# A change to a kernel

A Trainium2 kernel in raw Bass for eight cores. Each change is traced through the code before it is run; then its result is given, and at the end why.

## The inputs

From the reference program:

~~~python
D_MODEL = 1024
BATCH = 1
SEQ = 2048
DEPTH = 1
CHUNK = 64
N_MIXERS = 4
EXPAND = 2
D_INNER = EXPAND * D_MODEL
EPS = 1e-6
CONV_K = 31
FOX_HEAD_DIM = 128
FOX_HEADS = D_INNER // FOX_HEAD_DIM
QUERY_BLOCK = 128
GLA_HEADS = 4
GLA_KEY_DIM = D_INNER // 2
GLA_DK = GLA_KEY_DIM // GLA_HEADS
GLA_DV = D_INNER // GLA_HEADS
GLA_GATE_RANK = 16
GLA_GATE_NORM = 16.0
LRU_CONV_K = 4
LRU_BLOCKS = 16
LRU_BLOCK_W = D_INNER // LRU_BLOCKS
LRU_C = 8.0
kernel_name = "hybrid_interleaved_conv_fox_gla_rglru"
_drawn_inputs = setup_inputs
def setup_inputs(seed: int = 0) -> dict:
    key = jax.random.key(seed)
    ks = iter(jax.random.split(key, 40))
    f32 = jnp.float32
    def nrm(shape, scale):
        return jax.random.normal(next(ks), shape, f32) * scale
    def gain(shape):
        return 1.0 + nrm(shape, 0.01)
    n0, n1, n2, n3 = _count(0), _count(1), _count(2), _count(3)
    E, D = D_INNER, D_MODEL
    a0 = jax.random.uniform(next(ks), (n3, E), f32, 0.9, 0.999)
    s = a0 ** (1.0 / LRU_C)
    lam = jnp.log(s) - jnp.log1p(-s)
    return {
        "x": nrm((BATCH, SEQ, D), 1.0),
        "norm_g": gain((DEPTH, D)),
        "final_g": gain((D,)),
        "conv_w_in": nrm((n0, D, 3 * E), D ** -0.5),
        "conv_w_dw": nrm((n0, CONV_K, E), CONV_K ** -0.5),
        "conv_b_dw": nrm((n0, E), 0.02),
        "conv_ln_g": gain((n0, E)),
        "conv_ln_b": nrm((n0, E), 0.02),
        "conv_w_out": nrm((n0, E, D), E ** -0.5),
        "fox_w_in": nrm((n1, D, 4 * E + FOX_HEADS), D ** -0.5),
        "fox_b_f": 2.0 + nrm((n1, FOX_HEADS), 0.5),
        "fox_w_out": nrm((n1, E, D), E ** -0.5),
        "gla_w_in": nrm((n2, D, 2 * GLA_KEY_DIM + 2 * E), D ** -0.5),
        "gla_w_g1": nrm((n2, D, GLA_GATE_RANK), D ** -0.5),
        "gla_w_g2": nrm((n2, GLA_GATE_RANK, GLA_KEY_DIM), GLA_GATE_RANK ** -0.5),
        "gla_b_g": nrm((n2, GLA_KEY_DIM), 0.02),
        "gla_gn_g": gain((n2, GLA_DV)),
        "gla_w_out": nrm((n2, E, D), E ** -0.5),
        "lru_w_in": nrm((n3, D, 2 * E), D ** -0.5),
        "lru_w_conv": nrm((n3, LRU_CONV_K, E), LRU_CONV_K ** -0.5),
        "lru_b_conv": nrm((n3, E), 0.02),
        "lru_w_a": nrm((n3, LRU_BLOCKS, LRU_BLOCK_W, LRU_BLOCK_W), LRU_BLOCK_W ** -0.5),
        "lru_b_a": nrm((n3, E), 0.02),
        "lru_w_x": nrm((n3, LRU_BLOCKS, LRU_BLOCK_W, LRU_BLOCK_W), LRU_BLOCK_W ** -0.5),
        "lru_b_x": nrm((n3, E), 0.02),
        "lru_lam": lam,
        "lru_w_out": nrm((n3, E, D), E ** -0.5),
    }
def setup_inputs(seed=0):
    import zlib
    import numpy as np
    out = dict(_drawn_inputs(seed))
    spreads = {}
    factors = {'norm_g': 24.663,
     'final_g': 200.0,
     'conv_b_dw': 46.43,
     'conv_ln_g': 200.0,
     'conv_ln_b': 129.333}
    for name, (base, spread) in spreads.items():
        noise = np.random.default_rng([zlib.crc32(name.encode()), seed]).standard_normal(out[name].shape)
        drawn = base * np.exp(spread * noise) if base else spread * noise
        out[name] = __import__('jax').numpy.asarray(drawn.astype(out[name].dtype))
    for name, factor in factors.items():
        out[name] = (out[name] * factor).astype(out[name].dtype)
    return out
~~~

## The kernel

This version passes the check below. Parts that the changes do not touch are left out, as marked.

~~~python
from contextlib import ExitStack
import concourse.bass as bass
from concourse import mybir
CORES = 8
P = 128
SEQ = 2048
D = 1024
E = 2048
TAPS = 31
EPS = 1e-6
BLOCKS = E // P
PAIRS = BLOCKS // 2
KD = D // P
TOK = SEQ // CORES
TILES = TOK // P
PAD = 32
T = PAD + TOK
FIRST = PAD - (TAPS - 1)
X_PIECES = 4
KX = KD // X_PIECES
XC = 96
X_COLS = T // XC
BANK = 512
PART_A, PART_B, PART_G = 0, 1, 2
GATES_AFTER_PAIR = (0, 1, 1, 1, 1, 1, 1, 1)
ACT_TAPS = (14,) * 8
DVE_TAPS = tuple(TAPS - taps for taps in ACT_TAPS)
ADDS = tuple(taps // 2 for taps in ACT_TAPS)
ACT_STEP, DVE_STEP = 3.7, 3.7
LOOK = 6
HEAD_SPLITS = 3
RAW, SPLIT, PROD, PACC, SQ, UBANKS = 10, 5, 3, 6, 3, 4
BY_BLOCK = (0,)
LO_BY_DMA_FROM = 2
SPLIT_B = (3, 5, 7, 9, 11, 13, 15)
LATE = 3
RSTD_AT = 1, 1
OUT_FIRST = 3
SHIFT_PAIRS = 1
CENTER_PAIRS = 2
MERGE_AT = 8
TOTAL_PAIRS = 7
TOTALS_AT = (12, 16, 20)
SQUARES_AT = (1, 3, 5)
Y_GROUPS = [(0, 1), (1, 2)] + [(c, c + 2) for c in range(2, BLOCKS, 2)]
LAST_K = 4
Y_LO_1 = 10
WARM = 9, 5, 5, 4, 1
X_BC_K = 4
def chunk_order():
    order, gates = [(PART_G, 0)], iter(range(1, BLOCKS))
    for p in range(PAIRS):
        for blk in (2 * p, 2 * p + 1):
            order += [(PART_B, blk), (PART_A, blk)]
        order += [(PART_G, next(gates)) for _ in range(GATES_AFTER_PAIR[p])]
    return order + [(PART_G, blk) for blk in gates]
ORDER = chunk_order()
N_IN = len(ORDER)
N_ALL = N_IN + BLOCKS
AT = {chunk: i for i, chunk in enumerate(ORDER)}
def is_full(i):
    if i >= N_IN:
        return False
    kind, blk = ORDER[i]
    return kind == PART_G or kind == PART_B and blk not in SPLIT_B
FULL = [is_full(i) for i in range(N_ALL)]
RAW_GATES = 1 + sum(GATES_AFTER_PAIR[:PAIRS - 1])
def nth_split(i):
    return i - sum(FULL[:i])
SPLIT_CHUNKS = [i for i in range(N_ALL) if not FULL[i]]
def lo_on_dve(i):
    return i >= N_IN or ORDER[i][0] == PART_B or ORDER[i][1] < LO_BY_DMA_FROM
def nth_lo(i):
    return sum(lo_on_dve(j) == lo_on_dve(i) for j in SPLIT_CHUNKS if j < i)
def lo_slot_use(i):
    n = nth_split(i)
    return sum(not lo_on_dve(j) and (nth_split(j) - n) % SPLIT == 0 for j in SPLIT_CHUNKS if j < i) + 1
LAST_SPLIT_IN = max(i for i in SPLIT_CHUNKS if i < N_IN)
def out_after_y(g):
    return [k for k in (2 * g, 2 * g + 1) if OUT_FIRST <= k < BLOCKS]
TAP, MERGE, CENTER, TOTAL_C, TOTAL_S = "tap", "merge", "center", "total_c", "total_s"
def totals_at(p, n):
    steps = []
    if p == CENTER_PAIRS + 1 and n in TOTALS_AT:
        steps.append((TOTAL_C, TOTALS_AT.index(n)))
    if p > CENTER_PAIRS + 1 and p - 1 < TOTAL_PAIRS and n == TOTALS_AT[0]:
        steps.append((TOTAL_C, p - 1))
    if p == CENTER_PAIRS + 2 and n in SQUARES_AT:
        steps.append((TOTAL_S, SQUARES_AT.index(n)))
    if p > CENTER_PAIRS + 2 and p - 2 < TOTAL_PAIRS and n == SQUARES_AT[0]:
        steps.append((TOTAL_S, p - 2))
    return [(what, q, 0, side) for what, q in steps for side in range(2)]
def couples_of(p):
    if p in BY_BLOCK:
        return [(j, s) for s in range(2) for j in range(ADDS[p])]
    return [(j, s) for j in range(ADDS[p]) for s in range(2)]
def adds_of(p):
    if p in BY_BLOCK:
        return [(j, s) for s in range(2) for j in range(1, ADDS[p] + 1)]
    return [(j, 1) for j in range(1, ADDS[p] + 1)]
def add_side(p, s):
    return s if p in BY_BLOCK else 1
COUPLES = [(p, j, s) for p in range(PAIRS) for j, s in couples_of(p)]
COUPLE_AT = {couple: n for n, couple in enumerate(COUPLES)}
ADD_ORDER = [(p, j, s) for p in range(PAIRS) for j, s in adds_of(p)]
ADD_AT = {add: n for n, add in enumerate(ADD_ORDER)}
FILLS = [(p, j, s) for p, j, s in ADD_ORDER if j < ADDS[p]]
FILL_AT = {fill: n for n, fill in enumerate(FILLS)}
def conv_order():
    order = []
    for p in range(PAIRS):
        for n in range(2 * DVE_TAPS[p]):
            order.append((TAP, p, n // 2, n % 2))
            order += totals_at(p, n)
            if p and n == MERGE_AT:
                order += [(MERGE, p - 1, 0, side) for side in range(2)]
            if p == CENTER_PAIRS and n > MERGE_AT and (n - MERGE_AT) % 3 == 0 and (n - MERGE_AT) // 3 <= CENTER_PAIRS:
                order.append((CENTER, (n - MERGE_AT) // 3 - 1, 0, 0))
    return order + [(TOTAL_S, q, 0, side) for q in range(PAIRS - 2, TOTAL_PAIRS) for side in range(2)]
CONV = conv_order()
LAST_MERGES = [(MERGE, PAIRS - 1, 0, side) for side in range(2)]
TAPS_AND_MERGES = len(CONV)
CONV += LAST_MERGES
CONV_AT = {step: n for n, step in enumerate(CONV)}
def paced(count, budget, ready, fixed, cost):
    done, until, left = 0, [], 0.0
    for step in range(N_IN):
        left = min(left, 0.0) + budget - fixed(step)
        while done < count and left > 0 and ready(done) <= step:
            done, left = done + 1, left - cost
        until.append(done)
    return until
def split_next(step):
    return not FULL[step + LOOK] and lo_on_dve(step + LOOK)
def act_ready(n):
    p, _, s = COUPLES[n // 2]
    return AT[PART_A, 2 * p + add_side(p, s)] + (1 if p in (0, PAIRS - 1) else 2)
ACT_UNTIL = paced(2 * len(COUPLES), ACT_STEP, act_ready,
                  lambda i: 0.95 * (not FULL[i + LOOK]) * (1 if lo_on_dve(i + LOOK) else 2) + 0.28 * (ORDER[i][0] != PART_A), 0.41)
def adds_ready(products):
    done = 0
    while done < len(ADD_ORDER):
        p, j, side = ADD_ORDER[done]
        if 2 * COUPLE_AT[p, min(j, ADDS[p] - 1), side] + 2 > products:
            break
        done += 1
    return done
def dve_ready(n):
    what, p, _, _ = CONV[n]
    if what == MERGE:
        return next((i + 2 for i in range(N_IN) if ACT_UNTIL[i] >= 2 * COUPLE_AT[p, ADDS[p] - 1, 1] + 2), N_IN)
    return AT[PART_A, 2 * p + 1] + 1
DVE_UNTIL = paced(TAPS_AND_MERGES, DVE_STEP, dve_ready,
                  lambda i: 1.14 * split_next(i) + 0.37 * (ORDER[i][0] == PART_A), 0.40)
def step_of(n):
    return next((i for i in range(N_IN) if DVE_UNTIL[i] > n), N_IN)
def centered_at(p):
    return CONV_AT[(CENTER, p, 0, 0) if p < CENTER_PAIRS else (MERGE, p, 0, 1)]
SHIFT_STEP = step_of(CONV_AT[MERGE, SHIFT_PAIRS - 1, 0, 1]) + 1
SQUARE_STEP = [max(step_of(centered_at(p)) + 1, step_of(centered_at(0)) + 1 + p) for p in range(PAIRS)]
assert all(FULL[N_IN - LATE:N_IN]) and all(N_IN + k in SPLIT_CHUNKS for k in range(BLOCKS))
assert SHIFT_STEP + 2 <= step_of(CONV_AT[TAP, CENTER_PAIRS, 0, 0]) < N_IN
def conv_block_kernel(nc, xT, x_rows, ident_in, vec_in, w_dw, final_g, w_in, w_out, out):
    f32, f32r = mybir.dt.float32, mybir.dt.float32r
    ALU, ACT = mybir.AluOpType, mybir.ActivationFunctionType
    ctx = ExitStack()
    with ctx:
        base = 16512
        used = [base]
        def place(name, cols, dtype, at=None):
            if at is None:
                at = used[0]
                used[0] = at + 4 * cols
            return nc.alloc_sbuf_tensor_at(name, [P, cols], dtype, offset=at)
# ... lines 175 to 179 left out
        w_raw = place("w_raw", RAW * D, f32)
        w_hi = place("w_hi", SPLIT * D, f32r)
        w_lo = place("w_lo", SPLIT * D, f32r)
# ... lines 183 to 209 left out
        y_lo_2 = place("y_lo_2", (BLOCKS - Y_LO_1) * TOK, f32r, act_at)
        assert BLOCKS + Y_LO_1 <= 3 * KD * T // TOK and (BLOCKS - Y_LO_1) * TOK <= KD * T
        rows = place("rows", TILES * D, f32, v_at)
        fin_g = place("fin_g", D, f32, v_at + 4 * TILES * D)
        sq = place("sq", SQ * 2 * TOK, f32)
        var_bc = place("var_bc", TOK, f32)
        assert used[0] <= 229344, used[0]
# ... lines 217 to 220 left out
        u = [ctx.enter_context(nc.psum_tensor(f"u{n}", [P, BANK], f32)) for n in range(UBANKS)]
        acc = [ctx.enter_context(nc.psum_tensor(f"acc{n}", [P, BANK], f32)) for n in range(2)]
        bc_ps = ctx.enter_context(nc.psum_tensor("bc_ps", [P, BANK], f32))
        col_ps = ctx.enter_context(nc.psum_tensor("col_ps", [P, BANK], f32))
        shift, mean_bc, sq_bc = col_ps[:, 0:TOK], bc_ps[:, 0:TOK], bc_ps[:, TOK:2 * TOK]
        def part(t, n, size):
            return t[:, n * size:(n + 1) * size]
        def hk(t, k, lo=FIRST):
            return t[:, k * T + lo:(k + 1) * T]
        def stationary(t, i, k):
            at = (nth_split(i) % SPLIT) * D + k * P
            return t[:, at:at + P]
        def tap(c, k):
            return v[:, c * T + FIRST + k:c * T + FIRST + k + TOK]
        def weight(c, k):
            return wdw[:, c * TAPS + k:c * TAPS + k + 1]
        def blocks_in(t, g):
            lo, hi = Y_GROUPS[g]
            return t[:, lo * TOK:hi * TOK]
        def y_lo(lo, hi):
            if hi <= Y_LO_1:
                return y_lo_1[:, lo * TOK:hi * TOK]
            return y_lo_2[:, (lo - Y_LO_1) * TOK:(hi - Y_LO_1) * TOK]
        def blocks_of(t):
            return t.rearrange("p (c t) -> p c t", t=TOK)
        def over(ps, n):
            return ps.unsqueeze(1).broadcast_to([P, n, TOK])
        def sem(name):
            return ctx.enter_context(nc.semaphore(name))
        vec_in_sem, ident_loaded, wdw_in, fin_in = sem("vec_in"), sem("ident_in"), sem("wdw_in"), sem("fin_in")
        x_in = [sem(f"x_in{n}") for n in range(X_PIECES)]
        w_in_sem = [sem(f"w_in{n}") for n in range(RAW)]
        rows_in, rows_out = [sem(f"rows_in{n}") for n in range(TILES)], sem("rows_out")
        const_set, x_squared, x_added, x_folded = sem("const_set"), sem("x_squared"), sem("x_added"), sem("x_folded")
        x_col = sem("x_col")
        x_eps_set, x_rstd, x_diag, x_bc = sem("x_eps_set"), sem("x_rstd"), sem("x_diag"), sem("x_bc")
        x_gained, h_set, h_hi_set, h_lo_set = sem("x_gained"), sem("h_set"), sem("h_hi_set"), sem("h_lo_set")
        hi_set, neg_set, lo_set, mm_done = sem("hi_set"), sem("neg_set"), sem("lo_set"), sem("mm_done")
        lo_added = [sem(f"lo_added{n}") for n in range(SPLIT)]
        sig_ready, v_ready, gate_ready, raw_silu = sem("sig_ready"), sem("v_ready"), sem("gate_ready"), sem("raw_silu")
        first_gate = sem("first_gate")
        prod_ready, pool_added, tap_done = sem("prod_ready"), sem("pool_added"), sem("tap_done")
        conv_done, shift_bc, shift_set, centered = sem("conv_done"), sem("shift_bc"), sem("shift_set"), sem("centered")
        squared, sums_done, mean_sq = sem("squared"), sem("sums_done"), sem("mean_sq")
        total_c_set, total_s_set = sem("total_c_set"), sem("total_s_set")
        var_set, var_col = sem("var_set"), sem("var_col")
        v_eps_set, v_rstd, v_diag, v_bc = sem("v_eps_set"), sem("v_rstd"), sem("v_diag"), sem("v_bc")
        mean_off, scaled, swished, gated = sem("mean_off"), sem("scaled"), sem("swished"), sem("gated")
        y_hi_set, y_lo_set, out_done = sem("y_hi_set"), sem("y_lo_set"), sem("out_done")
        fin_scaled, summed, row_sq = sem("fin_scaled"), sem("summed"), sem("row_sq")
        row_eps_set, row_rstd, row_done = sem("row_eps_set"), sem("row_rstd"), sem("row_done")
        def wait_loaded(eng, i):
            eng.wait_ge(w_in_sem[i % RAW], 16 * (i // RAW + 1))
        def wait_lo(eng, i):
            if lo_on_dve(i):
                eng.wait_ge(lo_set, nth_lo(i) + 1)
            else:
                eng.wait_ge(lo_added[nth_split(i) % SPLIT], 16 * lo_slot_use(i))
        def wait_used(eng, i):
            eng.wait_ge(mm_done, i + 1)
        def wait_drained(eng, i):
            kind, blk = ORDER[i]
            eng.wait_ge({PART_A: v_ready, PART_B: sig_ready, PART_G: gate_ready}[kind], blk + 1)
        def free_split_slot(eng, i):
            n = nth_split(i)
            if n >= SPLIT:
                wait_used(eng, SPLIT_CHUNKS[n - SPLIT])
        def adds_through(p, j, side):
            return ADD_AT[p, j, side] + 1
        def taps_through(p, j, side):
            return 2 * sum(DVE_TAPS[:p]) + 2 * j + side + 1
        def wait_centered(eng, p):
            if p < CENTER_PAIRS:
                eng.wait_ge(centered, p + 1)
            else:
                eng.wait_ge(conv_done, 2 * p + 2)
        def source(i):
            if i < N_IN:
                kind, blk = ORDER[i]
                return w_in[kind * BLOCKS + blk]
            return w_out[i - N_IN]
        def wait_raw_free(eng, i):
            if FULL[i]:
                wait_used(eng, i)
            elif lo_on_dve(i):
                eng.wait_ge(lo_set, nth_lo(i) + 1)
            else:
                eng.wait_ge(neg_set, nth_lo(i) + 1)
        block = ctx.enter_context(nc.Block())
        @block.sync
        def _(sp):
            def load_w(i):
                if i >= RAW:
                    wait_raw_free(sp, i - RAW)
                sp.dma_start(part(w_raw, i % RAW, D), source(i)).then_inc(w_in_sem[i % RAW], 16)
            sp.dma_start(vec[:, :], vec_in).then_inc(vec_in_sem, 16)
            for n in range(X_PIECES):
                sp.dma_start(part(x_sb, n, KX * T), xT[n]).then_inc(x_in[n], 16)
            load_w(0)
            sp.dma_start(ident[:, :], ident_in).then_inc(ident_loaded, 16)
            load_w(1)
            sp.dma_start(wdw[:, :], w_dw).then_inc(wdw_in, 16)
            for i in range(2, N_ALL - LAST_K):
                load_w(i)
            sp.wait_ge(conv_done, BLOCKS)
            sp.dma_start(fin_g[:, :], final_g.partition_broadcast(P)).then_inc(fin_in, 16)
            for t in range(TILES):
                sp.dma_start(part(rows, t, D), x_rows[t * P:(t + 1) * P, :]).then_inc(rows_in[t], 16)
            for i in range(N_ALL - LAST_K, N_ALL):
                load_w(i)
            for t in range(TILES):
                for b in range(2):
                    sp.wait_ge(row_done, 2 * t + b + 1)
                    sp.dma_start(out[t * P:(t + 1) * P, b * BANK:(b + 1) * BANK],
                                 part(rows, 2 * t + b, BANK)).then_inc(rows_out, 16)
            sp.wait_ge(rows_out, 2 * TILES * 16)
        @block.scalar
        def _(act):
            def make_hi(i):
                if FULL[i]:
                    return
                wait_loaded(act, i)
                free_split_slot(act, i)
                nc.scalar.activation(part(w_hi, nth_split(i) % SPLIT, D), part(w_raw, i % RAW, D), ACT.Copy)\
                  .then_inc(hi_set, 1)
                if not lo_on_dve(i):
                    nc.scalar.activation(part(w_lo, nth_split(i) % SPLIT, D), part(w_raw, i % RAW, D), ACT.Copy,
                                         scale=-1.0).then_inc(neg_set, 1)
            def drain(i):
                kind, blk = ORDER[i]
                if kind == PART_A:
                    return
                act.wait_ge(mm_done, i + 1)
                if kind == PART_B:
                    if blk >= 2:
                        act.wait_ge(v_ready, blk - 1)
                    nc.scalar.activation(part(sig, blk % 2, T)[:, FIRST:T], u[i % UBANKS][:, FIRST:T], ACT.Sigmoid)\
                      .then_inc(sig_ready, 1)
                else:
                    nc.scalar.activation(part(gate, blk, TOK), u[i % UBANKS][:, 0:TOK],
                                         ACT.Copy if blk < RAW_GATES else ACT.Silu).then_inc(gate_ready, 1)
            def products(lo, hi):
                for r in range(lo, hi):
# ... lines 364 to 366 left out
                    if k == 0:
                        act.wait_ge(v_ready, c + 1)
                        if c >= PACC:
                            act.wait_ge(conv_done, c - PACC + 1)
                    if j == 0:
                        dst = part(pacc, c % PACC, 2 * TOK)
                    else:
                        fill = FILL_AT[p, j, add_side(p, s)]
                        if side == 0 and fill >= PROD and (p in BY_BLOCK or s == 0):
                            act.wait_ge(pool_added, adds_through(*FILLS[fill - PROD]))
                        dst = part(prod, 2 * (fill % PROD) + s, 2 * TOK)
                    dst = dst[:, side * TOK:(side + 1) * TOK]
# ... lines 379 to 381 left out
                    else:
                        nc.scalar.activation(dst, tap(c, k), ACT.Copy, scale=weight(c, k)).then_inc(prod_ready, 1)
            def square(p):
                wait_centered(act, p)
                if p >= SQ:
                    act.wait_ge(total_s_set, 2 * (p - SQ + 1))
                nc.scalar.activation(part(sq, p % SQ, 2 * TOK), part(conv, p, 2 * TOK), ACT.Square).then_inc(squared, 1)
            for n in range(X_PIECES):
                act.wait_ge(x_in[n], 16)
                nc.scalar.activation(part(x_sq, n, KX * T), part(x_sb, n, KX * T), ACT.Square).then_inc(x_squared, 1)
            for i in range(HEAD_SPLITS):
                make_hi(i)
            for n in range(X_PIECES):
                act.wait_ge(h_set, n + 1)
                nc.scalar.activation(part(h_hi, n, KX * T), part(h, n, KX * T), ACT.Copy).then_inc(h_hi_set, 1)
            for i in range(HEAD_SPLITS, LOOK):
                make_hi(i)
            act.wait_ge(wdw_in, 16)
            for i in range(N_IN - LATE):
                if i:
# ... lines 402 to 405 left out
                if i == SHIFT_STEP + 1:
                    act.wait_ge(shift_bc, 1)
                    nc.scalar.activation(shift, bc_ps[:, 0:TOK], ACT.Copy).then_inc(shift_set, 1)
                for p in range(PAIRS):
                    if SQUARE_STEP[p] == i:
# ... lines 411 to 416 left out
            make_hi(N_IN + 1)
            act.wait_ge(sums_done, 1)
            nc.scalar.activation(msq[:, :], bc_ps[:, 0:TOK], ACT.Square).then_inc(mean_sq, 1)
            act.wait_ge(gate_ready, RAW_GATES)
            act.wait_ge(first_gate, 1)
            nc.scalar.activation(gate[:, 0:RAW_GATES * TOK], gate[:, 0:RAW_GATES * TOK], ACT.Silu).then_inc(raw_silu, 1)
            act.wait_ge(var_col, TILES)
            act.wait_ge(v_rstd, 1)
            for t in range(TILES):
                nc.scalar.activation(diag[:, t * P:(t + 1) * P], ident[:, :], ACT.Copy, scale=v_r[:, t:t + 1])\
# ... lines 427 to 429 left out
            def swish(g):
                act.wait_ge(scaled, g + 1)
                for c in range(*Y_GROUPS[g]):
                    nc.scalar.activation(part(conv, c, TOK), part(conv, c, TOK), ACT.Silu,
                                         scale=lng[:, c:c + 1], bias=lnb[:, c:c + 1]).then_inc(swished, 1)
            def split_y(g):
                act.wait_ge(gated, g + 1)
                if g == 0:
                    wait_used(act, LAST_SPLIT_IN)
                nc.scalar.activation(blocks_in(y_hi, g), blocks_in(conv, g), ACT.Copy).then_inc(y_hi_set, 1)
            swish(0)
            for g in range(len(Y_GROUPS)):
# ... lines 442 to 448 left out
            for t in range(TILES):
                for b in range(2):
                    act.wait_ge(summed, 2 * t + b + 1)
                    nc.scalar.activation(u[2 * t + b][:, :], part(rows, 2 * t + b, BANK), ACT.Square,
                                         accum_out=row_ss[:, 2 * t + b:2 * t + b + 1]).then_inc(row_sq, 1)
        @block.vector
        def _(dve):
            def make_lo(i):
                if FULL[i] or not lo_on_dve(i):
                    return
                dve.wait_ge(hi_set, nth_split(i) + 1)
                slot = nth_split(i) % SPLIT
                nc.vector.tensor_tensor(part(w_lo, slot, D), part(w_raw, i % RAW, D),
                                        part(w_hi, slot, D).bitcast(f32), ALU.subtract).then_inc(lo_set, 1)
            def glu(i):
                kind, blk = ORDER[i]
                if kind != PART_A:
                    return
                dve.wait_ge(mm_done, i + 1)
                dve.wait_ge(sig_ready, blk + 1)
                nc.vector.tensor_tensor(part(v, blk, T)[:, FIRST:T], u[i % UBANKS][:, FIRST:T],
                                        part(sig, blk % 2, T)[:, FIRST:T], ALU.mult).then_inc(v_ready, 1)
            def conv_steps(lo, hi):
                for what, p, j, side in CONV[lo:hi]:
                    c = 2 * p + side
                    if what == TAP:
                        conv_tap(p, j, side, c)
                    elif what == MERGE:
                        dve.wait_ge(pool_added, adds_through(p, ADDS[p], add_side(p, side)))
                        dve.wait_ge(tap_done, taps_through(p, DVE_TAPS[p] - 1, side))
                        nc.vector.tensor_tensor(part(conv, c, TOK), dve_sum(p, side),
                                                part(pacc, c % PACC, 2 * TOK)[:, 0:TOK], ALU.add).then_inc(conv_done, 1)
                    elif what == TOTAL_C:
                        wait_centered(dve, p)
                        add_total(mean_bc, all_c, part(conv, c, TOK), c, total_c_set)
                    elif what == TOTAL_S:
                        dve.wait_ge(squared, p + 1)
                        add_total(sq_bc, all_s, part(sq, 2 * (p % SQ) + side, TOK), c, total_s_set)
                    else:
                        dve.wait_ge(shift_set, 1)
                        dve.wait_ge(conv_done, 2 * p + 2)
                        piece = blocks_of(part(conv, p, 2 * TOK))
                        nc.vector.tensor_tensor(piece, piece, over(shift, 2), ALU.subtract).then_inc(centered, 1)
            def add_total(total, all_of, piece, c, done):
                if c == 0:
                    nc.vector.tensor_scalar(total, piece, 1.0, None, op0=ALU.mult).then_inc(done, 1)
                    return
                dve.wait_ge(done, c)
                nc.vector.tensor_tensor(total if c < 2 * TOTAL_PAIRS - 1 else all_of[:, :], total, piece, ALU.add)\
                  .then_inc(done, 1)
            def dve_sum(p, side):
                return part(acc[side], p % 2, TOK)
            def conv_tap(p, j, side, c):
# ... lines 502 to 510 left out
                elif j == 0:
                    dve.wait_ge(shift_set, 1)
                    nc.vector.scalar_tensor_tensor(out=a, in0=tap(c, k), scalar=weight(c, k), in1=shift,
                                                   op0=ALU.mult, op1=ALU.subtract).then_inc(tap_done, 1)
                else:
                    nc.vector.scalar_tensor_tensor(out=a, in0=tap(c, k),
# ... lines 517 to 550 left out
            for n in range(X_PIECES):
                dve.wait_ge(h_hi_set, n + 1)
                nc.vector.tensor_tensor(part(h_lo, n, KX * T), part(h, n, KX * T),
                                        part(h_hi, n, KX * T).bitcast(f32), ALU.subtract).then_inc(h_lo_set, 1)
            for i in range(HEAD_SPLITS, LOOK):
                make_lo(i)
# ... lines 557 to 571 left out
            dve.wait_ge(mean_sq, 1)
            nc.vector.tensor_tensor(var_bc[:, :], sq_bc, msq[:, :], ALU.subtract).then_inc(var_set, 1)
            dve.wait_ge(var_set, 1)
            for t in range(TILES):
# ... lines 576 to 578 left out
            dve.wait_ge(var_col, TILES)
            nc.vector.tensor_scalar(v_eps, v_var, EPS, None, op0=ALU.add).then_inc(v_eps_set, 1)
            def take_mean_off(g):
                piece, n = blocks_of(blocks_in(conv, g)), Y_GROUPS[g][1] - Y_GROUPS[g][0]
                nc.vector.tensor_tensor(piece, piece, over(bc_ps[:, 0:TOK], n), ALU.subtract).then_inc(mean_off, 1)
            def scale(g):
                piece, n = blocks_of(blocks_in(conv, g)), Y_GROUPS[g][1] - Y_GROUPS[g][0]
                dve.wait_ge(mean_off, g + 1)
                nc.vector.tensor_tensor(piece, piece, over(col_ps[:, 0:TOK], n), ALU.mult).then_inc(scaled, 1)
            def apply_gate(g):
                hi = Y_GROUPS[g][1]
                dve.wait_ge(swished, hi)
                dve.wait_ge(raw_silu, 1)
                dve.wait_ge(gate_ready, max(hi, RAW_GATES))
                nc.vector.tensor_tensor(blocks_in(conv, g), blocks_in(conv, g), blocks_in(gate, g), ALU.mult)\
                  .then_inc(gated, 1)
            def split_y(g):
                dve.wait_ge(y_hi_set, g + 1)
                lo, hi = Y_GROUPS[g]
                if lo >= Y_LO_1:
                    wait_used(dve, N_IN - 1)
                nc.vector.tensor_tensor(y_lo(lo, hi), blocks_in(conv, g), blocks_in(y_hi, g).bitcast(f32),
                                        ALU.subtract).then_inc(y_lo_set, 1)
            for g in range(4):
                take_mean_off(g)
# ... lines 604 to 618 left out
            for t in range(TILES):
                dve.wait_ge(rows_in[t], 16)
                for b in range(2):
                    dve.wait_ge(out_done, 2 * t + b + 1)
                    nc.vector.tensor_tensor(part(rows, 2 * t + b, BANK), u[2 * t + b][:, :], part(rows, 2 * t + b, BANK),
                                            ALU.add).then_inc(summed, 1)
                dve.wait_ge(row_sq, 2 * t + 2)
                nc.vector.tensor_scalar(row_eps[:, t:t + 1], row_ss[:, 2 * t:2 * t + 1], row_ss[:, 2 * t + 1:2 * t + 2],
                                        float(D) * EPS, op0=ALU.add, op1=ALU.add).then_inc(row_eps_set, 1)
                dve.wait_ge(row_rstd, t + 1)
                dve.wait_ge(fin_scaled, 1)
# ... lines 630 to 635 left out
        def _(pool):
            pool.wait_ge(vec_in_sem, 16)
            for k in range(KD):
                if k % KX == 0:
                    pool.wait_ge(x_in[k // KX], 16)
                nc.gpsimd.tensor_scalar(part(xg, k, T), part(x_sb, k, T), nrm[:, k:k + 1], 1.0,
                                        op0=ALU.mult, op1=ALU.mult).then_inc(x_gained, 1)
            pool.wait_ge(const_set, 1)
            pool.wait_ge(x_eps_set, 1)
            nc.gpsimd.tensor_tensor(x_r, x_eps, half4[0:XC, 0:X_COLS], ALU.pow).then_inc(x_rstd, 1)
            def add_lo(i):
                if FULL[i] or lo_on_dve(i):
                    return
                pool.wait_ge(neg_set, nth_lo(i) + 1)
                slot = nth_split(i) % SPLIT
                pool.dma_start(part(w_lo, slot, D), source(i), accum_op=ALU.add).then_inc(lo_added[slot], 16)
            def add_products(lo, hi):
                for n in range(lo, hi):
                    p, j, side = ADD_ORDER[n]
                    first = side if p in BY_BLOCK else 0
                    at = ((2 * p + first) % PACC) * 2 * TOK
                    total = pacc[:, at:at + (side - first + 1) * 2 * TOK]
                    if j < ADDS[p]:
                        pool.wait_ge(prod_ready, 2 * COUPLE_AT[p, j, side] + 2)
                        if j > 1:
                            pool.wait_ge(pool_added, adds_through(p, j - 1, side))
                        at = (2 * (FILL_AT[p, j, side] % PROD) + first) * 2 * TOK
                        nc.gpsimd.tensor_tensor(total, total, prod[:, at:at + (side - first + 1) * 2 * TOK], ALU.add)\
                          .then_inc(pool_added, 1)
                    else:
                        pool.wait_ge(pool_added, adds_through(p, ADDS[p] - 1, side))
                        halves = total.rearrange("p (s h t) -> p s h t", h=2, t=TOK)
                        nc.gpsimd.tensor_tensor(halves[:, :, 0, :], halves[:, :, 0, :], halves[:, :, 1, :], ALU.add)\
                          .then_inc(pool_added, 1)
            for i in range(N_IN):
                if i + LOOK < N_IN:
                    add_lo(i + LOOK)
                add_products(adds_ready(ACT_UNTIL[i - 1]) if i else 0, adds_ready(ACT_UNTIL[i]))
            add_products(adds_ready(ACT_UNTIL[N_IN - 1]), len(ADD_ORDER))
            pool.wait_ge(v_eps_set, 1)
            nc.gpsimd.tensor_tensor(v_r, v_eps, half4[:, 0:TILES], ALU.pow).then_inc(v_rstd, 1)
            for t in range(TILES):
                pool.wait_ge(row_eps_set, t + 1)
                nc.gpsimd.tensor_tensor(row_r[:, t:t + 1], row_eps[:, t:t + 1], half4[:, 0:1], ALU.pow).then_inc(row_rstd, 1)
        @block.tensor
        def _(pe):
            pe.wait_ge(const_set, 4)
            def warm_up():
                for n in range(X_PIECES + 1):
                    if n:
                        pe.wait_ge(x_in[n - 1], 16)
                    for _ in range(WARM[n]):
                        nc.tensor.matmul(u[UBANKS - 1][:, 0:P], ones_e[:, :], ones_e[:, :], start=True, stop=True)
            warm_up()
            for half in range(2):
                pe.wait_ge(x_folded, half + 1)
                for n in range(X_COLS):
                    at = half * T + n * XC
                    last = nc.tensor.matmul(col_ps[0:XC, n:n + 1], x_sum[:, at:at + XC], ones[:, 0:1],
                                            start=half == 0 and n == 0, stop=half == 1, skip_group_check=True)
            last.then_inc(x_col, 1)
            def spread_x_rstd():
                pe.wait_ge(x_diag, X_COLS)
                for n in range(X_COLS):
                    last = nc.tensor.matmul(bc_ps[:, n * XC:(n + 1) * XC], ones[0:XC, :], diag[0:XC, n * XC:(n + 1) * XC],
                                            start=True, stop=True)
                last.then_inc(x_bc, 1)
            def spread_rstd():
                pe.wait_ge(v_diag, TILES)
                for t in range(TILES):
                    last = nc.tensor.matmul(col_ps[:, t * P:(t + 1) * P], ones[:, :], diag[:, t * P:(t + 1) * P],
                                            start=True, stop=True)
                last.then_inc(v_bc, 1)
            def project(i):
                lo = PAD if ORDER[i][0] == PART_G else FIRST
                to = u[i % UBANKS][:, 0:TOK] if lo == PAD else u[i % UBANKS][:, FIRST:T]
                if i >= UBANKS:
                    wait_drained(pe, i - UBANKS)
                if FULL[i]:
                    wait_loaded(pe, i)
                    for k in range(KD):
                        if i == 0:
                            if k == X_BC_K:
                                spread_x_rstd()
                            pe.wait_ge(x_gained, k + 1)
                        if i == 1 and k % KX == 0:
                            pe.wait_ge(h_set, k // KX + 1)
                        if (i - (N_IN - LATE), k) == RSTD_AT:
                            spread_rstd()
                        at = (i % RAW) * D + k * P
                        last = nc.tensor.matmul(to, w_raw[:, at:at + P], hk(h if i else xg, k, lo),
                                                start=k == 0, stop=k == KD - 1)
                else:
                    wait_lo(pe, i)
                    for k in range(KD):
                        if i == SPLIT_CHUNKS[0] and k % KX == 0:
                            pe.wait_ge(h_lo_set, k // KX + 1)
                        for n, (w, hp) in enumerate(((w_hi, h_hi), (w_hi, h_lo), (w_lo, h_hi))):
                            last = nc.tensor.matmul(to, stationary(w, i, k), hk(hp, k, lo),
                                                    start=k == 0 and n == 0, stop=k == KD - 1 and n == 2)
                last.then_inc(mm_done, 1)
            def sum_for_shift():
                for c in range(2 * SHIFT_PAIRS):
                    pe.wait_ge(conv_done, c + 1)
                    last = nc.tensor.matmul(bc_ps[:, 0:TOK], ones_s[:, :], part(conv, c, TOK),
                                            start=c == 0, stop=c == 2 * SHIFT_PAIRS - 1)
                last.then_inc(shift_bc, 1)
            def add_totals():
                pe.wait_ge(total_c_set, 2 * TOTAL_PAIRS)
                pe.wait_ge(total_s_set, 2 * TOTAL_PAIRS)
                nc.tensor.matmul(mean_bc, ones_e[:, :], all_c[:, :], start=True, stop=False, skip_group_check=True)
                nc.tensor.matmul(sq_bc, ones_e[:, :], all_s[:, :], start=False, stop=False, skip_group_check=True)
            def add_sums(p):
                wait_centered(pe, p)
                for side in range(2):
                    nc.tensor.matmul(mean_bc, ones_e[:, :], part(conv, 2 * p + side, TOK), start=False,
                                     stop=p == PAIRS - 1 and side == 1, skip_group_check=True)
                pe.wait_ge(squared, p + 1)
                for side in range(2):
                    last = nc.tensor.matmul(sq_bc, ones_e[:, :], part(sq, 2 * (p % SQ) + side, TOK), start=False,
                                            stop=p == PAIRS - 1 and side == 1, skip_group_check=True)
                if p == PAIRS - 1:
                    last.then_inc(sums_done, 1)
# ... lines 759 to 767 left out
            def wait_y(k):
                pe.wait_ge(y_lo_set, next(g for g, (lo, hi) in enumerate(Y_GROUPS) if k < hi) + 1)
            def out_step(k, t, b, last_k):
                i = N_IN + k
                y_parts = part(y_hi, k, TOK), y_lo(k, k + 1)
                for n, (y, w) in enumerate(((0, w_hi), (1, w_hi), (0, w_lo))):
                    at = (nth_split(i) % SPLIT) * D + b * BANK
                    last = nc.tensor.matmul(u[2 * t + b][:, :], y_parts[y][:, t * P:(t + 1) * P],
                                            w[:, at:at + BANK], start=k == 0 and n == 0, stop=last_k and n == 2)
                return last
            for k in range(BLOCKS - LAST_K):
                wait_lo(pe, N_IN + k)
                wait_y(k)
                for t in range(TILES):
                    for b in range(2):
                        if k == 0:
                            wait_drained(pe, N_IN - UBANKS + 2 * t + b)
                        last = out_step(k, t, b, False)
                last.then_inc(mm_done, 1)
# ... lines 787 to 794 left out
def kernel(**inputs):
# ... lines 796 to 799 left out
    def arr(name):
        return np.asarray(inputs[name])
    def by_partition(a):
        return np.ascontiguousarray(a.reshape(-1, P).T)
# ... lines 804 to 827 left out
    args = [nc.dram_tensor(f"{n}_dram", in_maps[0][n].shape, mb.dt.from_np(in_maps[0][n].dtype),
                           kind="ExternalInput").ap() for n in names]
    out = nc.dram_tensor("out_dram", (TOK, D), mb.dt.float32, kind="ExternalOutput").ap()
# ... lines 831 to 834 left out
~~~

## The check

Each version is built for the chip and then run in the instruction-level simulator with its race detector on. The run must end, and the outputs must be finite and agree with the reference within bounds. A version can fail by a data race, a semaphore race, a deadlock, NaN or inf, wrong values, a read of memory that it has not written, or a refusal by the build. The simulator fills memory that was never written with NaN and refuses most reads of bytes that still belong to an earlier tile. The race detector takes semaphore waits and drains, with what follows from them, as order. Queue order serves between TensorE's matmuls and transposes, except in the row-tile case below; on another engine it does not order a compute instruction's write after an earlier compute instruction's read, whatever the distance. It also counts as data races, when nothing orders them, two engines on one PSUM bank and 32-partition quadrant, reads included; two matmuls from different row tiles of one tiling mode into one bank and quadrant; and two Pool instructions in which different Q7 cores both read or both write the same 16 partitions, the cores being counted from each operand's start partition. A wait on an engine's compute instruction covers its earlier compute instructions. Most reads of SBUF or PSUM bytes last written under another tensor's name are refused, padding included.

## Change 1, to the kernel above

~~~diff
--- before.py
+++ after.py
@@ -29,10 +29,11 @@
 ACT_STEP, DVE_STEP = 3.7, 3.7
 LOOK = 6
 HEAD_SPLITS = 3
-RAW, SPLIT, PROD, PACC, SQ, UBANKS = 10, 5, 3, 6, 3, 4
+RAW, SPLIT, PROD, PACC, SQ, UBANKS = 6, 7, 3, 6, 3, 4
 BY_BLOCK = (0,)
-LO_BY_DMA_FROM = 2
-SPLIT_B = (3, 5, 7, 9, 11, 13, 15)
+FULL_W, LO_BY_DVE, LO_BY_NEG, HI_BY_CAST = "full", "lo_by_dve", "lo_by_neg", "hi_by_cast"
+LOOK_CAST = 8
+DMA_SEMS = 8
 LATE = 3
 RSTD_AT = 1, 1
 OUT_FIRST = 3
@@ -58,23 +59,38 @@
 N_IN = len(ORDER)
 N_ALL = N_IN + BLOCKS
 AT = {chunk: i for i, chunk in enumerate(ORDER)}
-def is_full(i):
+def way_of(i):
     if i >= N_IN:
-        return False
+        return LO_BY_DVE
     kind, blk = ORDER[i]
-    return kind == PART_G or kind == PART_B and blk not in SPLIT_B
-FULL = [is_full(i) for i in range(N_ALL)]
+    if kind == PART_G:
+        return FULL_W
+    if kind == PART_A:
+        return LO_BY_DVE if blk < 2 else HI_BY_CAST
+    if blk < 2:
+        return FULL_W
+    return LO_BY_DVE if blk % 2 else HI_BY_CAST
+WAY = [way_of(i) for i in range(N_ALL)]
+FULL = [way == FULL_W for way in WAY]
 RAW_GATES = 1 + sum(GATES_AFTER_PAIR[:PAIRS - 1])
+def nth(ways, i):
+    return sum(way in ways for way in WAY[:i])
 def nth_split(i):
-    return i - sum(FULL[:i])
+    return nth((LO_BY_DVE, LO_BY_NEG, HI_BY_CAST), i)
+def nth_raw(i):
+    return nth((FULL_W, LO_BY_DVE, LO_BY_NEG), i)
+def nth_hi(i):
+    return nth((LO_BY_DVE, LO_BY_NEG), i)
+def nth_dve_lo(i):
+    return nth((LO_BY_DVE,), i)
+def nth_neg(i):
+    return nth((LO_BY_NEG, HI_BY_CAST), i)
+def nth_cast(i):
+    return nth((HI_BY_CAST,), i)
 SPLIT_CHUNKS = [i for i in range(N_ALL) if not FULL[i]]
+RAW_CHUNKS = [i for i in range(N_ALL) if WAY[i] != HI_BY_CAST]
 def lo_on_dve(i):
-    return i >= N_IN or ORDER[i][0] == PART_B or ORDER[i][1] < LO_BY_DMA_FROM
-def nth_lo(i):
-    return sum(lo_on_dve(j) == lo_on_dve(i) for j in SPLIT_CHUNKS if j < i)
-def lo_slot_use(i):
-    n = nth_split(i)
-    return sum(not lo_on_dve(j) and (nth_split(j) - n) % SPLIT == 0 for j in SPLIT_CHUNKS if j < i) + 1
+    return WAY[i] == LO_BY_DVE
 LAST_SPLIT_IN = max(i for i in SPLIT_CHUNKS if i < N_IN)
 def out_after_y(g):
     return [k for k in (2 * g, 2 * g + 1) if OUT_FIRST <= k < BLOCKS]
@@ -136,7 +152,7 @@
     p, _, s = COUPLES[n // 2]
     return AT[PART_A, 2 * p + add_side(p, s)] + (1 if p in (0, PAIRS - 1) else 2)
 ACT_UNTIL = paced(2 * len(COUPLES), ACT_STEP, act_ready,
-                  lambda i: 0.95 * (not FULL[i + LOOK]) * (1 if lo_on_dve(i + LOOK) else 2) + 0.28 * (ORDER[i][0] != PART_A), 0.41)
+                  lambda i: 0.95 * {FULL_W: 0, LO_BY_NEG: 2}.get(WAY[i + LOOK], 1) + 0.28 * (ORDER[i][0] != PART_A), 0.41)
 def adds_ready(products):
     done = 0
     while done < len(ADD_ORDER):
@@ -230,6 +246,10 @@
         def stationary(t, i, k):
             at = (nth_split(i) % SPLIT) * D + k * P
             return t[:, at:at + P]
+        def split_slot(t, i):
+            return part(t, nth_split(i) % SPLIT, D)
+        def raw_slot(i):
+            return part(w_raw, nth_raw(i) % RAW, D)
         def tap(c, k):
             return v[:, c * T + FIRST + k:c * T + FIRST + k + TOK]
         def weight(c, k):
@@ -256,7 +276,8 @@
         x_eps_set, x_rstd, x_diag, x_bc = sem("x_eps_set"), sem("x_rstd"), sem("x_diag"), sem("x_bc")
         x_gained, h_set, h_hi_set, h_lo_set = sem("x_gained"), sem("h_set"), sem("h_hi_set"), sem("h_lo_set")
         hi_set, neg_set, lo_set, mm_done = sem("hi_set"), sem("neg_set"), sem("lo_set"), sem("mm_done")
-        lo_added = [sem(f"lo_added{n}") for n in range(SPLIT)]
+        lo_added = [sem(f"lo_added{n}") for n in range(DMA_SEMS)]
+        hi_cast = [sem(f"hi_cast{n}") for n in range(DMA_SEMS)]
         sig_ready, v_ready, gate_ready, raw_silu = sem("sig_ready"), sem("v_ready"), sem("gate_ready"), sem("raw_silu")
         first_gate = sem("first_gate")
         prod_ready, pool_added, tap_done = sem("prod_ready"), sem("pool_added"), sem("tap_done")
@@ -270,12 +291,13 @@
         fin_scaled, summed, row_sq = sem("fin_scaled"), sem("summed"), sem("row_sq")
         row_eps_set, row_rstd, row_done = sem("row_eps_set"), sem("row_rstd"), sem("row_done")
         def wait_loaded(eng, i):
-            eng.wait_ge(w_in_sem[i % RAW], 16 * (i // RAW + 1))
+            n = nth_raw(i)
+            eng.wait_ge(w_in_sem[n % RAW], 16 * (n // RAW + 1))
         def wait_lo(eng, i):
             if lo_on_dve(i):
-                eng.wait_ge(lo_set, nth_lo(i) + 1)
+                eng.wait_ge(lo_set, nth_dve_lo(i) + 1)
             else:
-                eng.wait_ge(lo_added[nth_split(i) % SPLIT], 16 * lo_slot_use(i))
+                eng.wait_ge(lo_added[nth_neg(i) % DMA_SEMS], 16 * (nth_neg(i) // DMA_SEMS + 1))
         def wait_used(eng, i):
             eng.wait_ge(mm_done, i + 1)
         def wait_drained(eng, i):
@@ -300,19 +322,22 @@
                 return w_in[kind * BLOCKS + blk]
             return w_out[i - N_IN]
         def wait_raw_free(eng, i):
-            if FULL[i]:
+            if WAY[i] == FULL_W:
                 wait_used(eng, i)
-            elif lo_on_dve(i):
-                eng.wait_ge(lo_set, nth_lo(i) + 1)
+            elif WAY[i] == LO_BY_DVE:
+                eng.wait_ge(lo_set, nth_dve_lo(i) + 1)
             else:
-                eng.wait_ge(neg_set, nth_lo(i) + 1)
+                eng.wait_ge(neg_set, nth_neg(i) + 1)
         block = ctx.enter_context(nc.Block())
         @block.sync
         def _(sp):
             def load_w(i):
-                if i >= RAW:
-                    wait_raw_free(sp, i - RAW)
-                sp.dma_start(part(w_raw, i % RAW, D), source(i)).then_inc(w_in_sem[i % RAW], 16)
+                if WAY[i] == HI_BY_CAST:
+                    return
+                n = nth_raw(i)
+                if n >= RAW:
+                    wait_raw_free(sp, RAW_CHUNKS[n - RAW])
+                sp.dma_start(raw_slot(i), source(i)).then_inc(w_in_sem[n % RAW], 16)
             sp.dma_start(vec[:, :], vec_in).then_inc(vec_in_sem, 16)
             for n in range(X_PIECES):
                 sp.dma_start(part(x_sb, n, KX * T), xT[n]).then_inc(x_in[n], 16)
@@ -339,13 +364,16 @@
             def make_hi(i):
                 if FULL[i]:
                     return
+                if WAY[i] == HI_BY_CAST:
+                    act.wait_ge(hi_cast[nth_cast(i) % DMA_SEMS], 16 * (nth_cast(i) // DMA_SEMS + 1))
+                    nc.scalar.activation(split_slot(w_lo, i), split_slot(w_hi, i).bitcast(f32), ACT.Copy, scale=-1.0)\
+                      .then_inc(neg_set, 1)
+                    return
                 wait_loaded(act, i)
                 free_split_slot(act, i)
-                nc.scalar.activation(part(w_hi, nth_split(i) % SPLIT, D), part(w_raw, i % RAW, D), ACT.Copy)\
-                  .then_inc(hi_set, 1)
-                if not lo_on_dve(i):
-                    nc.scalar.activation(part(w_lo, nth_split(i) % SPLIT, D), part(w_raw, i % RAW, D), ACT.Copy,
-                                         scale=-1.0).then_inc(neg_set, 1)
+                nc.scalar.activation(split_slot(w_hi, i), raw_slot(i), ACT.Copy).then_inc(hi_set, 1)
+                if WAY[i] == LO_BY_NEG:
+                    nc.scalar.activation(split_slot(w_lo, i), raw_slot(i), ACT.Copy, scale=-1.0).then_inc(neg_set, 1)
             def drain(i):
                 kind, blk = ORDER[i]
                 if kind == PART_A:
@@ -456,10 +484,9 @@
             def make_lo(i):
                 if FULL[i] or not lo_on_dve(i):
                     return
-                dve.wait_ge(hi_set, nth_split(i) + 1)
-                slot = nth_split(i) % SPLIT
-                nc.vector.tensor_tensor(part(w_lo, slot, D), part(w_raw, i % RAW, D),
-                                        part(w_hi, slot, D).bitcast(f32), ALU.subtract).then_inc(lo_set, 1)
+                dve.wait_ge(hi_set, nth_hi(i) + 1)
+                nc.vector.tensor_tensor(split_slot(w_lo, i), raw_slot(i), split_slot(w_hi, i).bitcast(f32),
+                                        ALU.subtract).then_inc(lo_set, 1)
             def glu(i):
                 kind, blk = ORDER[i]
                 if kind != PART_A:
@@ -643,12 +670,17 @@
             pool.wait_ge(const_set, 1)
             pool.wait_ge(x_eps_set, 1)
             nc.gpsimd.tensor_tensor(x_r, x_eps, half4[0:XC, 0:X_COLS], ALU.pow).then_inc(x_rstd, 1)
+            def cast_hi(i):
+                if WAY[i] != HI_BY_CAST:
+                    return
+                free_split_slot(pool, i)
+                pool.dma_start(split_slot(w_hi, i), source(i)).then_inc(hi_cast[nth_cast(i) % DMA_SEMS], 16)
             def add_lo(i):
                 if FULL[i] or lo_on_dve(i):
                     return
-                pool.wait_ge(neg_set, nth_lo(i) + 1)
-                slot = nth_split(i) % SPLIT
-                pool.dma_start(part(w_lo, slot, D), source(i), accum_op=ALU.add).then_inc(lo_added[slot], 16)
+                pool.wait_ge(neg_set, nth_neg(i) + 1)
+                pool.dma_start(split_slot(w_lo, i), source(i), accum_op=ALU.add)\
+                    .then_inc(lo_added[nth_neg(i) % DMA_SEMS], 16)
             def add_products(lo, hi):
                 for n in range(lo, hi):
                     p, j, side = ADD_ORDER[n]
@@ -667,7 +699,13 @@
                         halves = total.rearrange("p (s h t) -> p s h t", h=2, t=TOK)
                         nc.gpsimd.tensor_tensor(halves[:, :, 0, :], halves[:, :, 0, :], halves[:, :, 1, :], ALU.add)\
                           .then_inc(pool_added, 1)
+            for i in range(LOOK_CAST):
+                cast_hi(i)
+            for i in range(LOOK):
+                add_lo(i)
             for i in range(N_IN):
+                if i + LOOK_CAST < N_IN:
+                    cast_hi(i + LOOK_CAST)
                 if i + LOOK < N_IN:
                     add_lo(i + LOOK)
                 add_products(adds_ready(ACT_UNTIL[i - 1]) if i else 0, adds_ready(ACT_UNTIL[i]))
@@ -722,7 +760,7 @@
                             pe.wait_ge(h_set, k // KX + 1)
                         if (i - (N_IN - LATE), k) == RSTD_AT:
                             spread_rstd()
-                        at = (i % RAW) * D + k * P
+                        at = (nth_raw(i) % RAW) * D + k * P
                         last = nc.tensor.matmul(to, w_raw[:, at:at + P], hk(h if i else xg, k, lo),
                                                 start=k == 0, stop=k == KD - 1)
                 else:
~~~

### Trace

1. Hunks in order.
   - Constants: RAW 10→6, SPLIT 5→7; new way names, `LOOK_CAST = 8`, `DMA_SEMS = 8`.
   - `way_of`, `WAY`, `FULL` and the `nth_*` counters replace `is_full` and `nth_lo`.
   - The ACT_UNTIL cost is per way.
   - New helpers `split_slot` and `raw_slot`.
   - Semaphores: `lo_added` 5→8, new `hi_cast` ×8, `w_in_sem` 10→6.
   - `wait_loaded`, `wait_lo`, `wait_raw_free` and `load_w` use the new counts; SP skips cast chunks.
   - ACT `make_hi`: for a cast chunk it writes w_lo = -w_hi.
   - DVE `make_lo` waits `nth_hi`.
   - Pool: `cast_hi` DMAs into w_hi, `add_lo` is reindexed, a prologue is added, and the loop casts 8 ahead.
   - PE: the w_raw index for full chunks.

2. Layout. ORDER is 0 G0, 1 B0, 2 A0, 3 B1, 4 A1; pair p≥1 starts at 5p as B, A, B, A, G; 40..47 are gates; N_IN=48, N_ALL=64. Ways: 0, 1, 3 full; 2, 4 DVE; 5, 6 cast; 7 DVE; 8 cast; 9 full; 10, 11 cast; 12 DVE; 13 cast; 14 full; and so on. SPLIT_CHUNKS = 2, 4, 5, 6, 7, 8, 10, 11, 12, 13, 15, 16, 17, 18, 20... RAW_CHUNKS = 0, 1, 2, 3, 4, 7, 9, 12, 14, 17, 19... There are 21 casts. `LO_BY_NEG` is never used, so `nth_neg` equals `nth_cast`.

3. Space. The old sum is 10+5+5=20 units of D fp32; the new one is 6+7+7=20. The end address is unchanged. About 90 semaphores stand against the 256 on the core, of which some are reserved; the net growth is 7.

4. Is the new operand legal? `pool.dma_start(split_slot(w_hi, i), source(i))` writes float32r from float32 weights. The Trainium skill's DMA page says that a float32r destination always casts and that casts belong to the GpSimd queue. It is on that queue. The ACT negation reads `w_hi` bitcast to f32 and writes f32r in SBUF, which is ordinary for ScalarE. Arithmetic: lo = -hi + raw, so hi+lo restores raw whatever rounding the cast applies.

5. Can the cast overwrite a slot still in use? `cast_hi(11)` is split 7, slot 0; `free_split_slot` waits mm_done≥3, chunk 2, the slot's last user. `cast_hi(13)` is split 9 and waits chunk 5. PE's read of chunk 5 came after lo_added, which came after the negation read w_hi. A DVE chunk's w_hi reader finishes before `lo_set`, which PE awaits. Each old access is therefore behind mm_done. The w_lo write by ACT waits hi_cast, which follows that same pool wait. All three slot accesses are ordered.

6. Does PE see a finished w_hi? It waits `lo_added[n % 8]`; that DMA was issued after neg_set≥n+1, and ACT raised neg_set after the full hi_cast count. The Trainium skill's DMA page makes the full 16 the only proof of landing; each wait is for a multiple of 16.

7. Can two DMAs share one semaphore in flight? Cast 0 is chunk 5; cast 8 is chunk 18, split 13, and waits chunk 10's mm_done. PE passed chunk 5 before that, so ACT's hi_cast[0]≥16 wait had passed too. `lo_added[0]`'s second use follows cast 8 and so follows PE's first wait on it. The last cast, n=20, has the same distance of eight casts, more than ten splits, against a slot distance of seven. No race on either array.

8. Counters. `hi_set` now rises only for DVE chunks: chunk 7 waits hi_set≥3, after chunks 2 and 4. `lo_set` counts the same chunks. `wait_raw_free` receives only RAW_CHUNKS, so its `neg_set` arm is never taken. w_raw: chunk 9 has raw index 6, slot 0, and waits chunk 0 used; 14 waits lo_set of chunk 2; PE reads `nth_raw(i) % RAW`. Writer and reader agree.

9. Does Pool stall at the start? After x_r it casts 5 and 6 without a wait, then `add_lo(5)` waits neg_set≥1. ACT reaches make_hi(5) in `range(HEAD_SPLITS, LOOK)` after h_hi; h needs x_r, which Pool already issued. Chunk 4's load needs no slot wait. This start runs.

10. Does the loop deadlock? Pool iteration i waits in cast_hi(i+8): i=3→chunk 2, i=5→chunk 5, i=8→7, i=10→10, i=13→12, i=15→15. The awaited chunk is at most i. That chunk needs its w_lo (for a cast chunk, `add_lo` of itself, at iteration i-6 or, for chunk 5, in the prologue; for a DVE chunk, DVE's `make_lo`), make_hi at ACT step i-6 (before the loop for chunks below 6), and the drain of i-4, by ACT or, for an A chunk, by DVE, around step i-3. ACT products at step i may wait on an add of Pool iteration i, whose needs lie at earlier ACT steps or earlier in step i. `add_lo(i+6)` needs make_hi(i+6) at ACT step i, the old pattern, and its cast was issued at iteration i-2. A DVE merge comes at least two steps after its products. The wait graph points backwards, with the loop body of ACT (lines 402 to 405) left out.

11. Tail loads. Chunk 52's load now waits chunk 46 used, and chunk 46 contains `spread_rstd`, which needs ACT's v_diag. ACT's printed `make_hi(N_IN + 1)` stands shortly before the diag loop, and nothing printed between them makes another hi. Chunk 49's load waits only chunk 43, before the spread. If hi chunks go in ascending order, 52 comes after the diag loop; this trap closes.

12. Output phase. make_hi(54) needs load 54, which needs lo_set of 48; make_hi(55) needs chunk 48 used and lo_set of 49. From 53 on, the old five-slot rule already demanded the use of k-5, which is stricter. One looser point: SP issues fin_g after load 59, which now waits lo_set of 53 where it waited 49. The wait on fin_in lies in a left-out part; `dve.wait_ge(fin_scaled, 1)` is printed at the end, past the output matmuls. This stays a residual risk.

13. Pace and assertions. ACT's cost per pair falls from five units to four, so merges come no later in the main. Merge of pair 0 lands near step 10, SHIFT_STEP near 11, and pair 2's taps begin no earlier than AT[A5]+1=14; 13≤14 holds, by estimate. `WAY[i + LOOK]` reaches 53, within 64.

14. Forecast: a pass. The riskiest new access is the casting DMA into a reused w_hi slot, closed by `free_split_slot(pool, i)`. What could still break it is a deadlock through left-out tail code around fin_g.

Verdict before the run: it passes the check (chance of passing: 80 in 100).

### Result

The version passed the check.

## Why change 1 passed

A near version deadlocked:

~~~text
DeadlockException: Deadlock detected!
simulate(): machine quiescent with 46 timeline(s) still parked — deadlock:
  core 0 I-112: parked on SemWait { wait: SyncWait { sync_type: semaphore, id: 133, ant_name: Some("mm_done"), wait_mode: sem_ge_imm, wait_value: Some(10), wait_reg: None }, receive_overhead_ns: 0 }
  core 0 I-1793: parked on SemWait { wait: SyncWait { sync_type: semaphore, id: 133, ant_name: Some("mm_done"), wait_mode: sem_ge_imm, wait_value: Some(6), wait_reg: None }, receive_overhead_ns: 8 }
[cut]
~~~

From that version to this one:

~~~diff
--- before.py
+++ after.py
@@ -702,4 +702,6 @@
             for i in range(LOOK_CAST):
                 cast_hi(i)
+            for i in range(LOOK):
+                add_lo(i)
             for i in range(N_IN):
                 if i + LOOK_CAST < N_IN:
~~~

The change could most easily have broken at the first cast chunk. ORDER puts B2 at index 5, so chunk 5 is `HI_BY_CAST`, and its w_lo is complete only after a Pool `add_lo(5)`. The Pool main loop issues `add_lo(i + LOOK)` with LOOK 6, so it starts at chunk 6. The prologue `for i in range(LOOK): add_lo(i)` is what covers chunk 5, the only non-DVE split chunk below 6. In the earlier kernel the first chunk whose w_lo was completed by DMA was 6, so no prologue was needed.

The near version lacks those two lines. PE then sits at chunk 5 in `wait_lo`, for `lo_added[0]` to reach 16. The next increment of that semaphore belongs to cast 8, chunk 18, which lies further on. `mm_done` stays at 5.

The message's waits for 6 and 10 fit this. A wait for 6 is chunk 5 used: likely Pool's `free_split_slot` in `cast_hi(13)`, or ACT's drain of chunk 5. The wait for 10 is likely SP loading chunk 24, whose raw slot chunk 9 holds. The message does not name the engines, and its list is cut. The deciding rule comes from the code: every awaited count needs an issued increment.

On a chip. No chip run of this version is shown, and a pass in the simulator leaves that open.

The trace in hindsight. The forecast was right. Step 9 decided it: it has `add_lo(5)` issued after the casts and its negation reachable, though it does not say that the loop alone would start at chunk 6. Steps 5, 6 and 10 recount correctly.

Step 7 says "more than ten splits" of the last cast, and there it is true: from cast 12 (chunk 25, split 18) to cast 20 (chunk 38, split 29) it is eleven. It would not hold for every reuse: from cast 2 (chunk 8, split 5) to cast 10 (chunk 21, split 15) it is exactly ten. Both exceed the slot distance of seven, so its conclusion stands.

Steps 10, 11 and 12 rested partly on left-out lines, and step 13 on an estimate. The pass settles, in the simulator, the doubts over fin_g, the tail and the assertions.

To carry over. When a chunk moves to a path that needs an extra producer step issued by a look-ahead loop, check that the first such chunk's index is at least the look-ahead, or that a prologue issues the step for the earlier ones.
